# A change to a kernel

A Trainium2 kernel in raw Bass. Each change is traced through the code before it is run; then its result is given, and at the end why.

## The inputs

From the reference program:

~~~python
D_MODEL = 1024
BATCH = 1
SEQ = 128
DEPTH = 2
DEC_BATCH = 1
DEC_SEQ = 256
PAST_LEN = 128
GRID_W = 64
RW_HEADS = 4
RW_N = 64
RW_W = RW_HEADS * RW_N
RW_LORA_W = 64
RW_LORA_A = 64
RW_LORA_G = 128
RW_DIR = RW_LORA_W + RW_LORA_A + RW_LORA_G
RW_IN = 3 * RW_W + 2 * RW_DIR
RW_GN_EPS = 64e-5
GLA_HEADS = 4
GLA_DK = 32
GLA_DV = 64
GLA_QK = GLA_HEADS * GLA_DK
GLA_W = GLA_HEADS * GLA_DV
GLA_LORA = 16
GLA_DIR = GLA_LORA + GLA_W
GLA_IN = 2 * GLA_QK + GLA_W + 2 * GLA_DIR
GLA_TAU = 16.0
GLA_CHUNK = 64
DIFF_HEADS = 4
DIFF_D = 64
DIFF_W = DIFF_HEADS * 2 * DIFF_D
DIFF_IN = 3 * DIFF_W
Q_BLOCK = 128
ROPE_BASE = 10000.0
MIX_W = RW_W + GLA_W + DIFF_W
IN_W = RW_IN + GLA_IN + DIFF_IN
D_FF = 2816
N_MOD = 9
LN_EPS = 1e-5
NORM_EPS = 1e-6
ALPHA = (2 * DEPTH) ** 0.25
BETA = (8 * DEPTH) ** -0.25
F32 = jnp.float32
kernel_name = 'hybrid_rwkv7_gla_diffattn_dit_step'
~~~

The reference program's inputs, by name, type and shape:

~~~text
x_prompt: float32 [1, 128, 1024]
x_sample: float32 [1, 256, 1024]
state_rwkv: float32 [1, 2, 2, 4, 64, 64]
state_gla: float32 [1, 2, 2, 4, 32, 64]
cache_diff_k: float32 [1, 2, 128, 4, 128]
cache_diff_v: float32 [1, 2, 128, 4, 128]
c: float32 [1, 1024]
c_ctx: float32 [1024]
w_ada: float32 [2, 1024, 9216]
b_ada: float32 [2, 9216]
ln_g: float32 [2, 3, 1024]
ln_b: float32 [2, 3, 1024]
ffn_w_gate: float32 [2, 2, 1024, 2816]
ffn_w_up: float32 [2, 2, 1024, 2816]
ffn_w_down: float32 [2, 2, 2816, 1024]
w_in: float32 [2, 1024, 3872]
w_out: float32 [2, 1024, 1024]
rw_mu: float32 [2, 2, 1280]
rw_k_k: float32 [2, 256]
rw_k_a: float32 [2, 256]
rw_w0: float32 [2, 2, 256]
rw_w_up: float32 [2, 2, 64, 256]
rw_a0: float32 [2, 2, 256]
rw_a_up: float32 [2, 2, 64, 256]
rw_g_up: float32 [2, 2, 128, 256]
rw_r_k: float32 [2, 2, 4, 64]
rw_gn_g: float32 [2, 2, 256]
rw_gn_b: float32 [2, 2, 256]
gla_a_up: float32 [2, 2, 16, 128]
gla_a_b: float32 [2, 2, 128]
gla_gn_g: float32 [2, 64]
diff_lam: float32 [2, 4, 64]
diff_gn_g: float32 [2, 128]
~~~

## The kernel

This version passes the check below. Parts that the changes do not touch are left out, as marked.

~~~python
import math
from contextlib import ExitStack
import numpy as np
import concourse.bass as bass
from concourse import mybir
F32 = mybir.dt.float32
I32 = mybir.dt.int32
FR = mybir.dt.float32r
ALU = mybir.AluOpType
ACT = mybir.ActivationFunctionType
AX = mybir.AxisListType.X
P = 128
# ... lines 13 to 15 left out
GROUPS = 3
TOK = GROUPS * P
# ... lines 18 to 23 left out
RW_W = 256
# ... lines 25 to 28 left out
GLA_DK = 32
GLA_LORA = 16
GLA_TAU = 16.0
# ... lines 32 to 36 left out
LN_EPS = 1e-5
NORM_EPS = 1e-6
RW_GN_EPS = 64e-5
DECAY = -math.exp(-0.5)
CHUNK = 64
WPAD = TOK + 3
WIN = slice(1, WPAD - 1)
GLA_HALVES = (64, 32, 16)
GLA_BASE = 16
GLA_CLAMP = 80.0
# ... lines 47 to 61 left out
def pcol(g):
    return 1 + P * g + (g > 0)
# ... lines 64 to 135 left out
class Line:
    def __init__(self, eng, sem):
        self.eng, self.sem, self.n = eng, sem, 0
    def step(self, ins):
        ins.then_inc(self.sem, 1)
        self.n += 1
    def settle(self):
        self.eng.wait_ge(self.sem, self.n)
    def link(self, ins):
        self.step(ins)
        self.settle()
# ... lines 147 to 157 left out
def trunk_kernel(nc, x_in, c_in, consts, weights, w_ad, par_in, ln_in, row_in, bgate_in, rw_state_in, gla_state_in,
                 kc_in, vc_in, y_out, rw_out, gla_out, k_out, v_out, dumps=None):
    with ExitStack() as ctx:
        def sb(name, shape):
            return ctx.enter_context(nc.sbuf_tensor(name, shape, F32))
        every = []
        def sem(name, lasting=False):
            s = ctx.enter_context(nc.semaphore(name))
            if not lasting:
                every.append(s)
            return s
        ps = [ctx.enter_context(nc.psum_tensor(f"bank{i}", [P, 512], F32)) for i in range(8)]
# ... lines 170 to 189 left out
        arena, arena_r = with_rounded("arena", [P, 23660])
        def con(name):
            return const[:, CONST[name]]
        ident = con("ident")
# ... lines 194 to 227 left out
        psh = put(10 * WPAD).rearrange("p (i t) -> p i t", i=10)
# ... lines 229 to 238 left out
        praw = put(10 * WPAD).rearrange("p (i t) -> p i t", i=10)
# ... lines 240 to 255 left out
        gz = put(2 * TOK).rearrange("p (d t) -> p d t", d=2)
        ge = put(2 * TOK).rearrange("p (d t) -> p d t", d=2)
# ... lines 258 to 272 left out
        kr = put(2 * 2 * 2 * WPAD).rearrange("p (d i s t) -> p d i s t", d=2, i=2, s=2)
        be = put(2 * 2 * WPAD).rearrange("p (d i t) -> p d i t", d=2, i=2)
        kh = put(2 * 2 * WPAD).rearrange("p (d i t) -> p d i t", d=2, i=2)
        vt = put(GROUPS * RW_W).rearrange("p (g n) -> p g n", g=GROUPS)
# ... lines 277 to 280 left out
        def wide():
            return put(2 * WPAD).rearrange("p (i t) -> p i t", i=2)
        pp, kk, kn, rkd = wide(), wide(), wide(), wide()
        put.at = 0
        sw, sa, cs = wide(), wide(), wide()
# ... lines 286 to 292 left out
        put.at = ffn_mark + 2 * WPAD
# ... lines 294 to 296 left out
        assert put.at <= ffn_mark + 10 * WPAD
# ... lines 298 to 309 left out
        assert put.at <= ffn_mark + 10 * WPAD
# ... lines 311 to 319 left out
        att_max = small[:, 20:24].rearrange("p (b c) -> p b c", b=2)
        att_r = small[:, 24:28].rearrange("p (b c) -> p b c", b=2)
        att_sum = small[:, 28:52].rearrange("p (u c) -> p u c", c=2)
        diff_ss = small[:, 52:64]
        gla_ss = small[:, 64:88]
        gn_mean = small[:, 88:112]
# ... lines 326 to 332 stand in the diff
        y_stored = sem("y_stored", True)
        par_loaded = sem("par_loaded", True)
        lnrow_loaded = sem("lnrow_loaded", True)
        gate_bias_loaded = sem("gate_bias_loaded", True)
        meeting = sem("meeting")
        mods_done = sem("mods_done")
# ... lines 339 to 407 left out
        rw_loaded = sem("rw_loaded", True)
        gla_silu = sem("gla_silu")
        gla_var = sem("gla_var")
        gla_std = sem("gla_std")
        squares = sem("squares")
# ... lines 413 to 418 stand in the diff
        lora_mm = sem("lora_mm")
        rates_ready = sem("rates_ready")
        cum_ready = sem("cum_ready")
        decay_exp = sem("decay_exp")
        decay_used = sem("decay_used")
# ... lines 424 to 478 left out
        with nc.Block() as block:
            @block.scalar
            def _(sc):
                sc.dma_start(silu_c[:, :, :], c_in).then_inc(x_loaded, 16)
                sc.dma_start(const[:, :], consts).then_inc(x_loaded, 16)
                sc.dma_start(x[:, :, :], x_in).then_inc(x_loaded, 16)
                sc.wait_ge(x_loaded, 16 * FIRST_DMAS)
# ... lines 486 to 492 stand in the diff
                def _(sp):
                    rounds = N_CHUNKS // RING
                    def load(n, slot):
                        sp.dma_start(ring[:, slot, :], weights[l, n]).then_inc(arrived[slot], 16)
                    for s in range(RING):
# ... lines 498 to 506 left out
                def _(pe):
                    def chunk(n, turn=0):
                        pe.wait_ge(arrived[n % RING], 16 * (n // RING + 1) + 16 * turn)
                    def modulation(j):
# ... lines 511 to 524 left out
                        for i in range(16):
                            if i % 4 == 0:
                                pe.wait_ge(mod_row_ready, 4 * j + i // 4 + 1)
                            mm = pe.matmul(ps[6][:, 2 * i:2 * i + 2], mod_row[0:2, i * P:i * P + P], ident[0:2, 0:2],
# ... lines 529 to 537 left out
                    def turn_x(j):
                        for k in range(KT):
# ... lines 540 to 542 left out
                            for g in range(GROUPS):
                                if k == 0 and j > 0:
                                    pe.wait_ge(x_ready, GROUPS * (j - 1) + g + 1)
                                mm = pe.transpose(bank[:, g * P:g * P + P], x[:, g, k * P:k * P + P], ident)
# ... lines 547 to 653 left out
                    def attention():
                        for u in range(8):
                            src = (qd if u < 4 else kd)[:, u % 4, P:TOK]
                            pe.matmul(ps[u][:, 0:LAT], con("rope_rot"), src, start=True, stop=True).then_inc(rope_mm, 1)
# ... lines 658 to 671 left out
                        def turn(u):
# ... lines 673 to 675 left out
                            for b in range(1 if u < HEADS else 3):
                                mm = pe.transpose(ps[6][:, b * P:b * P + P], att[:, u % 2, b * P:b * P + P], ident)
# ... lines 678 to 695 left out
                    def gla():
# ... lines 697 to 712 left out
                        for d in range(2):
                            for g in range(GROUPS):
                                mm = pe.transpose(ps[6 + d][:, g * P:g * P + P], g_kl[:, d, g * P:g * P + P], ident)
                            mm.then_inc(gla_keys_mm, 1)
                        pe.wait_ge(gla_keysT, 2)
                        for i in range(GROUPS):
                            for d in range(2):
# ... lines 720 to 733 left out
                                                   skip_group_check=True)
                                mm.then_inc(gla_out_mm, 1)
                                if i < 2:
                                    if i == 1:
                                        pe.wait_ge(gla_state, d + 1)
# ... lines 739 to 756 stand in the diff
                                    mm = pe.matmul(ps[4 * d + 2 * i + part][:, 0:WPAD - 2],
                                                   rw_up[lo:lo + 64, d, i * P:i * P + P],
                                                   psh[lo:lo + 64, 8 + d, WIN], start=True, stop=True)
                            mm.then_inc(lora_mm, 1)
                        for d in range(2):
                            pe.wait_ge(bonus_in, d + 1)
                            for g in range(GROUPS):
                                for i in range(2):
                                    mm = pe.matmul(ps[4 * d][:, 4 * g:4 * g + 4], rkd[:, i, pcol(g):pcol(g) + P],
                                                   r_k[:, d, i, :], start=(i == 0), stop=(i == 1))
                            mm.then_inc(bonus_mm, 1)
                    def rwkv_units():
                        for i in range(GROUPS):
                            for d in range(2):
                                t = slice(pcol(ORDER[d][i]), pcol(ORDER[d][i]) + P)
# ... lines 772 to 780 left out
                            for d in range(2):
                                t = slice(pcol(ORDER[d][i]), pcol(ORDER[d][i]) + P)
# ... lines 783 to 787 left out
                                for hp in range(2):
                                    pe.transpose(ps[4 * d + 3][:, hp * P:hp * P + P], be[:, d, hp, t], ident)
                                    mm = pe.transpose(ps[4 * d + 3][:, 256 + hp * P:256 + hp * P + P], kh[:, d, hp, t], ident)
# ... lines 791 to 809 left out
                            for d in range(2):
                                g = ORDER[d][i]
                                pe.wait_ge(inv_ready, 2 * (RW_LEVELS * i + RW_LEVELS - 1) + d + 1)
                                for h in range(HEADS):
                                    v = vt[:, g, 64 * h:64 * h + 64]
# ... lines 815 to 818 left out
                            for s in range(2):
                                for d in range(2):
                                    lo = 64 * (s if d == 0 else 1 - s)
                                    t = slice(pcol(ORDER[d][i]) + lo, pcol(ORDER[d][i]) + lo + 64)
# ... lines 823 to 914 left out
                def _(sc):
                    own = Line(sc, line_s)
                    def round_unit(stretch, u, place, turn=0, du=0):
# ... lines 918 to 920 left out
                        sc.activation(place, unit_of(FIRST[stretch], u), ACT.Copy).then_inc(w_rounded, 1)
                    def modulation(j):
                        for b in range(4):
                            sc.wait_ge(mod_row_mm, 6 * j + b + 1)
                            sc.activation(mod_row[0:2, b * 512:b * 512 + 512], ps[b][0:2, :],
                                          ACT.Copy).then_inc(mod_row_ready, 1)
                    def gates(j):
                        for c in range(2):
                            for n in range(2):
                                sc.wait_ge(gate_wide, 4 * j + 2 * c + n + 1)
                                sc.activation(gate[:, c, n * 512:n * 512 + 512], ps[4 + 2 * c + n][:, :], ACT.Copy,
                                              scale=1.0 if j == 1 else 0.5).then_inc(gate_ready, 1)
                    def turn_x(j):
# ... lines 934 to 938 left out
                        for k in range(1, KT, 2):
                            sc.wait_ge(turned, KT * j + k + 1)
                            sc.activation(full[:, k, 0:P], ps[1][:, 0:P], ACT.Identity, bias=cond[:, k, 0:1],
                                          scale=cond[:, 8 + k, 0:1])
                            sc.activation(full[:, k, P:TOK], ps[1][:, P:TOK], ACT.Identity, bias=cond[:, k, 1:2],
                                          scale=cond[:, 8 + k, 1:2]).then_inc(turn_odd, 1)
                        for k in range(KT):
# ... lines 946 to 949 left out
                            sc.activation(h_hi[:, k, :], full[:, k, :], ACT.Copy).then_inc(h_rounded, 1)
# ... lines 951 to 969 left out
                    def norm(j):
                        sc.wait_ge(stats_ready, j + 1)
                        sc.activation(ln_r[:, :, 0], ln_mv[:, :, 1], ACT.Sqrt, bias=eps_col[:, 0:1]).then_inc(std_ready, 1)
                        sc.wait_ge(rstd_ready, j + 1)
                        for g in range(GROUPS):
                            sc.activation(x[:, g, :], x[:, g, :], ACT.Identity, bias=ln_r[:, g, 2:3],
                                          scale=ln_r[:, g, 1:2]).then_inc(normed, 1)
                    def project():
# ... lines 978 to 993 left out
                        sc.activation(adT[0:64, :], ps[0][0:64, 0:TOK], ACT.Copy).then_inc(feat_out, 1)
                        for i in range(2 * N_FEAT):
# ... lines 996 to 1001 left out
                            if i < 10:
                                sc.activation(praw[:, i, 1:1 + P], bank[:, 0:P], ACT.Copy)
                                out = praw[:, i, pcol(1):pcol(1) + LAT]
                                src, scale = bank[:, P:TOK], 1.0
                            elif i < 12:
                                out, src, scale = (qg, bank[:, 0:TOK], GLA_DK ** -0.5) if i == 10 else (kg, bank[:, 0:TOK], 1.0)
                            elif i < 20:
                                out, src, scale = (qd if i < 16 else kd)[:, i % 4, :], bank[:, 0:TOK], 1.0
                            sc.activation(out, src, ACT.Copy, scale=scale).then_inc(feat_out, 1)
                        for u in range(GROUPS * N_TOKM):
# ... lines 1012 to 1019 left out
                            sc.activation(out, ps[(2 if q % 2 else 5) + g][:, 0:256], ACT.Copy).then_inc(tokm_out, 1)
                    def attention():
# ... lines 1022 to 1024 left out
                        sc.activation(lam4[:, 2:4], lam4[:, 0:2], ACT.Exp).then_inc(lam_exp, 1)
                        def exponents(u):
# ... lines 1027 to 1030 left out
                            for c in range(2):
                                ins = sc.activation(e_sb[:, u % 2, c, 0:n], ps[2 * (u % 3) + c][:, 0:n], ACT.Exp,
                                                    bias=att_max[:, u % 2, c:c + 1], scale=DIFF_D ** -0.5,
                                                    accum_out=att_sum[:, u, c:c + 1])
                            ins.then_inc(exp_done, 1)
                        def weights_out(u):
# ... lines 1037 to 1040 left out
                            sc.activation(attT[:, u % 2, 0:n], ps[6][:, 0:n], ACT.Copy).then_inc(weightsT_ready, 1)
                        def outputs(u):
# ... lines 1043 to 1046 left out
                            sc.activation(mixed[:, g, 512 + h * P:512 + h * P + P], ps[7][:, 0:P],
                                          ACT.Copy).then_inc(att_out, 1)
# ... lines 1049 to 1052 left out
                                weights_out(i - 2)
                            if i >= 3:
                                outputs(i - 3)
                        sc.wait_ge(att_var, 1)
                        sc.activation(diff_ss, diff_ss, ACT.Sqrt).then_inc(att_std, 1)
                        sc.wait_ge(stored, 32)
# ... lines 1059 to 1068 stand in the diff
                            sc.wait_ge(gla_dist, u + 1)
                            if u % GLA_LEVELS < GLA_LEVELS - 1:
                                own.link(sc.activation(g_exp[:, b, 0, :], g_dist[:, b, :], ACT.Abs))
                                sc.activation(g_exp[:, b, 0, :], g_exp[:, b, 0, :], ACT.Exp,
                                              scale=-1.0 / GLA_TAU).then_inc(gla_exp, 1)
                            else:
                                sc.activation(g_exp[:, b, 0, :], g_dist[:, b, :], ACT.Exp, scale=1.0 / GLA_TAU)
                                sc.activation(g_exp[:, b, 1, :], g_dist[:, b, :], ACT.Exp,
                                              scale=-1.0 / GLA_TAU).then_inc(gla_exp, 1)
                        for d in range(2):
                            sc.wait_ge(gla_last, d + 1)
                            sc.activation(g_e0[:, d, :], gb[:, d, :], ACT.Exp, scale=1.0 / GLA_TAU)
                            sc.activation(g_kl[:, d, :], g_kl[:, d, :], ACT.Exp, scale=1.0 / GLA_TAU).then_inc(gla_last_exp, 1)
                        for d in range(2):
                            sc.wait_ge(gla_keys_mm, d + 1)
                            sc.activation(g_klt[:, d, :], ps[6 + d][:, 0:TOK], ACT.Copy).then_inc(gla_keysT, 1)
                        for i in range(GROUPS):
                            for d in range(2):
                                sc.wait_ge(gla_out_mm, 2 * i + d + 1)
                                sc.activation(g_o[:, d, ORDER[d][i], :], ps[2 * (i % 2) + d][:, 0:GLA_W],
                                              ACT.Copy).then_inc(gla_out_read, 1)
                        sc.activation(gd[:, :, :, :], gd[:, :, :, :], ACT.Silu).then_inc(gla_silu, 1)
                        sc.wait_ge(gla_state, 2)
                        sc.dma_start(gla_out[l], g_st[:, :, 0, :]).then_inc(stored, 16)
                        sc.wait_ge(gla_var, 1)
                        sc.activation(gla_ss, gla_ss, ACT.Sqrt).then_inc(gla_std, 1)
# ... lines 1095 to 1112 stand in the diff
                                ins = sc.activation(sa[:, i, WIN], ps[4 * d + 2 * i + 1][:, 0:WPAD - 2], ACT.Sigmoid,
                                                    bias=a0[:, d, i:i + 1])
                            ins.then_inc(rates_ready, 1)
                            sc.wait_ge(cum_ready, d + 1)
                            sc.activation(pp[:, :, WIN], cs[:, :, WIN], ACT.Exp, scale=DECAY)
                            own.link(sc.activation(sw[:, :, WIN], sw[:, :, WIN], ACT.Exp, scale=DECAY))
                            sc.activation(cs[:, :, WIN], cs[:, :, WIN], ACT.Exp, scale=-DECAY).then_inc(decay_exp, 1)
                    def rwkv_units():
                        for i in range(GROUPS):
                            for d in range(2):
                                sc.wait_ge(raw_mm, 2 * i + d + 1)
                                sc.activation(bk[:, d, :], ps[4 * d + 3][:, :], ACT.Copy).then_inc(bk_ready, 1)
                            for v in range(1, RW_LEVELS):
                                for d in range(2):
                                    sc.wait_ge(lx_mm, 2 * ((RW_LEVELS - 1) * i + v - 1) + d + 1)
                                    sc.activation(wsb[:, d, :, :], ps[4 * d][:, :], ACT.Copy).then_inc(lx_ready, 1)
                    def rwkv_gates():
                        sc.dma_start(rw_out[l], st[:, :, 0, :]).then_inc(stored, 16)
                        for d in range(2):
                            for g in range(GROUPS):
                                sc.wait_ge(gates_mm, GROUPS * d + g + 1)
                                ins = sc.activation(ggate[:, d, g, :], ps[1 + 3 * d + g][:, 0:256], ACT.Copy)
                        ins.then_inc(gates_out, 1)
                        sc.wait_ge(rw_var, 1)
                        sc.activation(gn_var, gn_var, ACT.Sqrt).then_inc(rw_std, 1)
                        sc.wait_ge(stored, 64)
                    def mix_out():
                        for m in range(2):
                            round_unit("out", m, out_w_hi[:, m, :])
                        for k in range(1, KT, 2):
                            sc.wait_ge(mix_turned, k + 1)
                            sc.activation(mixT[:, k, :], ps[1][:, 0:TOK], ACT.Copy).then_inc(mix_odd, 1)
                        for k in range(KT):
# ... lines 1146 to 1149 left out
                            sc.activation(mixT_hi[:, k, :], mixT[:, k, :], ACT.Copy).then_inc(mix_rounded, 1)
# ... lines 1151 to 1180 left out
                def _(ve):
# ... lines 1182 to 1186 left out
                    def modulation(j):
                        ve.wait_ge(gate_bias_loaded, 16 * NMIX * l + 16 * (j + 1))
                        for n in range(2):
                            ve.wait_ge(mod_row_mm, 6 * j + 5 + n)
                            ins = ve.tensor_tensor(gate_row[:, n * 512:n * 512 + 512], ps[4 + n][0:2, :],
                                                   gate_row[:, n * 512:n * 512 + 512], ALU.add)
                        ins.then_inc(gate_row_ready, 1)
                        ve.wait_ge(mods_done, j + 1)
                        own.link(ve.tensor_tensor(cond[:, :, :], ps[6][:, 0:32].rearrange("p (i c) -> p i c", c=2),
                                                  b_mod[:, j, :].unsqueeze(2).to_broadcast([P, 16, 2]), ALU.add))
# ... lines 1197 to 1234 left out
                    def norm(j):
                        ve.wait_ge(acc_done, j + 1)
                        for g in range(GROUPS):
                            for n in range(2):
                                ins = ve.tensor_tensor(res_tmp[:, g, n * 512:n * 512 + 512], ps[2 + 2 * g + n][:, :],
                                                       gate[:, min(g, 1), n * 512:n * 512 + 512], ALU.mult)
                        ins.then_inc(acc_read, 1)
# ... lines 1242 to 1249 left out
                        for g in range(GROUPS):
                            ins = ve.bn_aggr(ln_mv[:, g, :], ln_stat[:, g, :])
                        ins.then_inc(stats_ready, 1)
# ... lines 1253 to 1281 left out
                    def attention():
# ... lines 1283 to 1326 left out
                        own.link(ve.reciprocal(diff_ss, diff_ss))
                        for u in range(GROUPS * HEADS):
                            part = mixed[:, u // HEADS, 512 + (u % HEADS) * P:512 + (u % HEADS) * P + P]
                            own.step(ve.scalar_tensor_tensor(part, part, diff_ss[:, u:u + 1], diff_gn, ALU.mult, ALU.mult))
                    def gla():
                        own.step(ve.memset(g_att[:, :, :, :], 0.0))
                        for d in range(2):
                            ve.wait_ge(gla_log_abs, d + 1)
                            own.link(ve.scalar_tensor_tensor(gz[:, d, :], gz[:, d, :], 0.0, ge[:, d, :], ALU.min, ALU.subtract))
                            a, b, keep = gb[:, d, :], gz[:, d, :], gla_keep[:, d, :]
# ... lines 1337 to 1339 left out
                        def distance(u):
# ... lines 1341 to 1347 left out
                            ins = ve.tensor_tensor(out, b, b[:, :, at:at + 1].to_broadcast([P, TOK // width, width]),
                                                   ALU.subtract)
                            if v == GLA_LEVELS - 1:
                                own.link(ins)
                                ins = ve.tensor_scalar(g_dist[:, u % 2, :], g_dist[:, u % 2, :], -GLA_CLAMP * GLA_TAU,
                                                       GLA_CLAMP * GLA_TAU, ALU.max, ALU.min)
                            ins.then_inc(gla_dist, 1)
                        def scale(u):
# ... lines 1356 to 1362 left out
                        def read(u):
                            d, v = u // GLA_LEVELS, u % GLA_LEVELS
                            mask = gla_base[:, d, :] if v == GLA_LEVELS - 1 else halves[:, 1 - d, GLA_HALVES[v].bit_length() - 1, :]
                            mask = mask.bitcast(I32).unsqueeze(1).to_broadcast([P, GROUPS, P])
                            ve.wait_ge(gla_att_mm, u + 1)
                            for h in range(HEADS):
                                own.step(ve.copy_predicated(g_att[:, d, h, :].rearrange("p (g t) -> p g t", g=GROUPS), mask,
                                                            ps[4 * (u % 2) + h][:, 0:TOK].rearrange("p (g t) -> p g t", g=GROUPS)))
                            own.settle()
# ... lines 1372 to 1374 left out
                        for u in range(n + 1):
                            if u + 1 < n:
                                distance(u + 1)
                            if u < n:
                                scale(u)
                            if u >= 1:
                                read(u - 1)
                        for d in range(2):
                            b = gb[:, d, :].rearrange("p (g t) -> p g t", g=GROUPS)
                            last = b[:, :, P - 1:P] if d == 0 else b[:, :, 0:1]
                            ve.tensor_tensor(g_kl[:, d, :].rearrange("p (g t) -> p g t", g=GROUPS),
                                             last.to_broadcast([P, GROUPS, P]), b, ALU.subtract).then_inc(gla_last, 1)
# ... lines 1387 to 1390 left out
                        for i in range(2):
                            for d in range(2):
                                ve.wait_ge(gla_state_mm, 2 * i + d + 1)
                                if i == 0:
                                    ve.tensor_tensor(g_st[:, d, 0, :], ps[4 + d][:, 0:GLA_W], con("gla_blk"),
                                                     ALU.mult).then_inc(gla_state, 1)
                                else:
                                    end = P * ORDER[d][i] + (P - 1 if d == 0 else 0)
                                    own.link(ve.tensor_tensor(g_sq[:, d, 0, :], ps[4 + d][:, 0:GLA_W], con("gla_blk"), ALU.mult))
# ... lines 1400 to 1410 left out
                        own.link(ve.reciprocal(gla_ss, gla_ss))
                        own.link(ve.tensor_tensor(o, o, gla_ss.unsqueeze(2).to_broadcast(heads), ALU.mult))
                        own.link(ve.tensor_tensor(o, o, row("gla_g").unsqueeze(1).to_broadcast(heads), ALU.mult))
                        ve.wait_ge(gla_silu, 1)
                        own.link(ve.tensor_tensor(g_o[:, :, :, :], g_o[:, :, :, :], gd[:, :, :, :], ALU.mult))
                        own.step(ve.tensor_tensor(mixed[:, :, 256:512], g_o[:, 0, :, :], g_o[:, 1, :, :], ALU.add))
                    def rwkv():
                        own.step(ve.memset(st[:, :, 0, :], 0.0))
                        own.step(ve.tensor_scalar(ka1, prm("k_a"), -1.0, 1.0, ALU.mult, ALU.add))
                        for i in range(2):
                            own.step(ve.tensor_scalar(kn[:, i, WIN], psh[:, 4 + i, WIN], prm("k_k")[:, i:i + 1], None, ALU.mult))
                        own.settle()
# ... lines 1423 to 1433 stand in the diff
                            for i in range(2):
                                a, b, keep = cs[:, i, WIN], sw[:, i, WIN], rw_keep[:, d, WIN]
                                if d == 1:
                                    a, b, keep = a[:, ::-1], b[:, ::-1], keep[:, ::-1]
                                own.step(ve.tensor_tensor_scan(a, keep, b, 0.0, ALU.mult, ALU.add))
                            own.settle()
                            ve.tensor_tensor(sw[:, :, WIN], cs[:, :, WIN], sw[:, :, WIN], ALU.subtract).then_inc(cum_ready, 1)
                            for i in range(2):
                                own.step(ve.tensor_scalar(kn[:, i, WIN], sa[:, i, WIN], prm("k_a")[:, i:i + 1], ka1[:, i:i + 1],
                                                          ALU.mult, ALU.add))
# ... lines 1444 to 1449 stand in the diff
                            own.step(ve.tensor_tensor(kh[:, d, :, WIN], kn[:, :, WIN], cs[:, :, WIN], ALU.mult))
                            own.step(ve.tensor_tensor(be[:, d, :, WIN], sa[:, :, WIN], cs[:, :, WIN], ALU.mult))
                            own.step(ve.tensor_tensor(kr[:, d, :, 0, WIN], kk[:, :, WIN], sw[:, :, WIN], ALU.mult))
                            own.step(ve.tensor_tensor(kr[:, d, :, 1, WIN], r_, pp[:, :, WIN], ALU.mult))
                            for g in range(GROUPS):
                                first = pcol(g) + (CHUNK - 1 if d == 0 else 0)
                                own.step(ve.tensor_copy(pend[:, d, :, 2 * g:2 * g + 2], pp[:, :, first:first + CHUNK + 1:CHUNK]))
                            own.settle()
                            ve.wait_ge(bonus_mm, d + 1)
                            own.link(ve.tensor_copy(bonus[:, 12 * d:12 * d + 12], ps[4 * d][:, 0:12]))
                            ve.sem_inc(decay_used, 1)
                    def rwkv_units():
                        for i in range(GROUPS):
                            for d in range(2):
                                ve.wait_ge(prod_mm, 2 * i + d + 1)
                                mask = rw_mask[:, d, :].unsqueeze(1).to_broadcast([P, 2, 256])
                                for h in range(HEADS):
                                    own.step(ve.tensor_tensor(m4[:, d, h, :].rearrange("p (s n) -> p s n", s=2),
                                                              ps[4 * d + h][:, :].rearrange("p (s n) -> p s n", s=2), mask,
                                                              ALU.mult))
                                own.settle()
                                ve.sem_inc(prod_ready, 1)
                            for d in range(2):
                                ve.wait_ge(raw_mm, 2 * i + d + 1)
                                for h in range(2):
                                    own.step(ve.tensor_copy(am[:, d, h::2, :], ps[4 * d + h][:, 0:256].rearrange(
                                        "p (h n) -> p h n", h=2)))
                                own.settle()
                                wide = [P, HEADS, P]
                                m0 = halves[:, d, 0, :].unsqueeze(1).to_broadcast(wide)
                                m0t = halves[:, 1 - d, 0, :].unsqueeze(1).to_broadcast(wide)
                                one = ident.unsqueeze(1).to_broadcast(wide)
                                own.step(ve.tensor_tensor(xz[:, 0, d, :, :], m4[:, d, :, 0:P], m0t, ALU.mult))
                                own.step(ve.tensor_tensor(xz[:, 1, d, :, :], am[:, d, :, :], m0, ALU.mult))
                                own.settle()
                                own.step(ve.tensor_tensor(xz[:, 0, d, :, :], one, xz[:, 0, d, :, :], ALU.subtract))
                                ve.tensor_tensor(xz[:, 1, d, :, :], one, xz[:, 1, d, :, :], ALU.subtract).then_inc(inv_ready, 1)
                            for v in range(1, RW_LEVELS):
                                for d in range(2):
# ... lines 1489 to 1491 left out
                                    for s in range(n):
                                        ins = ve.tensor_tensor(xz[:, s, d, :, :], xz[:, s, d, :, :],
                                                               ps[4 * d + 1 + s][:, :].rearrange("p (h n) -> p h n", h=HEADS),
                                                               ALU.subtract)
                                    ins.then_inc(inv_ready, 1)
                            for s in range(2):
# ... lines 1498 to 1506 left out
                                for d in range(2):
# ... lines 1508 to 1511 left out
                                    blk = con("ones_blk").unsqueeze(1).to_broadcast([P, 2, P])
# ... lines 1513 to 1516 left out
                                    for hp in range(2):
                                        own.step(ve.tensor_scalar(state[:, hp * P:hp * P + P], stmp[:, d, hp * P:hp * P + P],
                                                                  pend[:, d, hp, 2 * g + c:2 * g + c + 1], None, ALU.mult))
                                    own.settle()
# ... lines 1521 to 1523 left out
                    def rwkv_gates():
# ... lines 1525 to 1529 left out
                        own.link(ve.tensor_tensor(y, y, gn_mean.unsqueeze(2).to_broadcast(heads), ALU.subtract))
# ... lines 1531 to 1533 left out
                        for d in range(2):
                            own.step(ve.tensor_tensor(
                                gtmp2[:, d, :, :].rearrange("p g (h n) -> p (g h) n", h=HEADS),
                                vt[:, :, :].rearrange("p g (h n) -> p (g h) n", h=HEADS),
                                bonus[:, 12 * d:12 * d + 12].unsqueeze(2).to_broadcast([P, 12, 64]), ALU.mult))
                        ve.wait_ge(rw_std, 1)
                        own.link(ve.reciprocal(gn_var, gn_var))
                        own.link(ve.tensor_tensor(y, y, gn_var.unsqueeze(2).to_broadcast(heads), ALU.mult))
                        for d in range(2):
                            wide = [P, GROUPS, 256]
                            gain = row("gn_g")[:, 256 * d:256 * d + 256].unsqueeze(1).to_broadcast(wide)
                            shift = row("gn_b")[:, 256 * d:256 * d + 256].unsqueeze(1).to_broadcast(wide)
# ... lines 1546 to 1550 left out
                        own.step(ve.tensor_tensor(mixed[:, :, 0:256], yall[:, 0, :, :], yall[:, 1, :, :], ALU.add))
# ... lines 1552 to 1590 left out
                def _(po):
                    def norm(j):
                        for g in range(GROUPS):
                            po.wait_ge(scaled, GROUPS * j + g + 1)
                            po.tensor_tensor(x[:, g, :], x[:, g, :], lnrow[:, 1, :], ALU.add).then_inc(x_ready, 1)
                        if j < NMIX - 1:
                            po.dma_start(gate_row[:, :], bgate_in[l, :, j + 1, :]).then_inc(gate_bias_loaded, 16)
                        if j == 1:
                            po.wait_ge(x_ready, GROUPS * (j + 1))
                            po.dma_start(lnrow[:, :, :], ln_in[l, j + 1].partition_broadcast(P)).then_inc(lnrow_loaded, 16)
                    def rwkv_units():
                        for i in range(GROUPS):
                            for v in range(1, RW_LEVELS):
                                for d in range(2):
                                    if v == 1:
                                        po.wait_ge(inv_ready, 2 * RW_LEVELS * i + d + 1)
                                    else:
                                        po.wait_ge(lx_mm, 2 * ((RW_LEVELS - 1) * i + v - 2) + d + 1)
                                    po.tensor_tensor(off[:, d, :, :], am[:, d, :, :],
                                                     halves[:, d, v, :].unsqueeze(1).to_broadcast([P, HEADS, P]),
                                                     ALU.mult).then_inc(off_ready, 1)
                    po.dma_start(par[:, :], par_in[l]).then_inc(par_loaded, 16)
                    po.dma_start(wad[:, :, :], w_ad[l]).then_inc(par_loaded, 16)
                    po.dma_start(rows[:, :], row_in[l].partition_broadcast(P)).then_inc(par_loaded, 16)
                    po.dma_start(gate_row[:, :], bgate_in[l, :, 0, :]).then_inc(gate_bias_loaded, 16)
                    po.dma_start(kc, kc_in[l]).then_inc(par_loaded, 16)
                    po.dma_start(vc, vc_in[l]).then_inc(par_loaded, 16)
                    po.dma_start(lnrow[:, :, :], ln_in[l, 0].partition_broadcast(P)).then_inc(lnrow_loaded, 16)
                    meet = Meeting(po)
                    norm(0)
                    meet()
                    meet()
# ... lines 1623 to 1628 stand in the diff
                    po.dma_start(lnrow[:, :, :], ln_in[l, 1].partition_broadcast(P)).then_inc(lnrow_loaded, 16)
                    meet()
                    norm(1)
                    norm(2)
            for q in every:
                nc.gpsimd.sem_clear(q)
# ... lines 1635 to 1640 left out
def kernel(**inputs):
# ... lines 1642 to 1717 left out
    ins = {"x_in": xx, "c_in": cc, "consts": shape_constants(), "weights": weights, "w_ad": ad, "par_in": par,
# ... lines 1719 to 1738 left out
~~~

## The check

Each version is built for the chip and then run in the instruction-level simulator with its race detector on. The run must end, and the outputs must be finite and agree with the reference within bounds. A version can fail by a data race, a semaphore race, a deadlock, NaN or inf, wrong values, a read of memory that it has not written, or a refusal by the build. The simulator fills memory that was never written with NaN and refuses most reads of bytes that still belong to an earlier tile.

## Change 1, to the kernel above

~~~diff
--- before.py
+++ after.py
@@ -326,7 +326,7 @@
         gn_var = small[:, 112:136]
         bonus = small[:, 136:160]
         diff_gn = lnrow[:, 1, 0:P]
-        eps_col = sb("eps_col", [P, 1])
+        eps_col = sb("eps_col", [P, 2])
         arrived = [sem(f"arrived{s}") for s in range(RING)]
         used = sem("used")
         x_loaded = sem("x_loaded", True)
@@ -413,6 +413,7 @@
         norm_mm = sem("norm_mm")
         norm_sq = sem("norm_sq")
         norm_root = sem("norm_root")
+        kk_ready = sem("kk_ready")
         values_mm = sem("values_mm")
         values_out = sem("values_out")
         lora_in = sem("lora_in")
@@ -486,7 +487,8 @@
                 sc.activation(silu_c[:, :, :], silu_c[:, :, :], ACT.Silu)
             @block.vector
             def _(ve):
-                ve.memset(eps_col[:, :], LN_EPS)
+                ve.memset(eps_col[:, 0:1], LN_EPS)
+                ve.memset(eps_col[:, 1:2], -0.5)
         with nc.Fori(0, DEPTH) as l:
             with nc.Block() as block:
                 @block.sync
@@ -739,18 +741,20 @@
                                     pe.matmul(ps[4 + d][:, 0:GLA_W], g_klt[:, d, t], vg[:, g, :], start=True,
                                               stop=True).then_inc(gla_state_mm, 1)
                     def rwkv():
+                        for g in range(GROUPS):
+                            for i in range(2):
+                                mm = pe.transpose(ps[6 + g // 2][:, g % 2 * 256 + i * P:g % 2 * 256 + i * P + P],
+                                                  psh[:, 6 + i, pcol(g):pcol(g) + P], ident)
+                        mm.then_inc(values_mm, 1)
                         pe.wait_ge(squares, 1)
                         for i in range(2):
-                            mm = pe.matmul(ps[i][:, 0:WPAD - 2], con("ones_blk"), kk[:, i, WIN], start=True, stop=True)
+                            mm = pe.matmul(ps[4 + i][:, 0:WPAD - 2], con("ones_blk"), kk[:, i, WIN], start=True, stop=True)
                         mm.then_inc(norm_mm, 1)
-                        for g in range(GROUPS):
-                            for i in range(2):
-                                mm = pe.transpose(ps[2 + g][:, i * P:i * P + P], psh[:, 6 + i, pcol(g):pcol(g) + P], ident)
-                        mm.then_inc(values_mm, 1)
-                        pe.wait_ge(norm_sq, 1)
-                        pe.wait_ge(values_out, 1)
-                        pe.wait_ge(lora_in, 1)
-                        for d in range(2):
+                        for d in range(2):
+                            pe.wait_ge(lora_in, d + 1)
+                            if d == 1:
+                                pe.wait_ge(norm_sq, 1)
+                                pe.wait_ge(values_out, 1)
                             for i in range(2):
                                 for part in range(2):
                                     lo = 64 * part
@@ -1059,10 +1063,12 @@
                     def gla():
                         for d in range(2):
                             sc.wait_ge(gla_log_mm, d + 1)
-                            own.link(sc.activation(gz[:, d, :], ps[6 + d][:, 0:TOK], ACT.Identity,
+                            own.step(sc.activation(gz[:, d, :], ps[6 + d][:, 0:TOK], ACT.Identity,
                                                    bias=prm("gla_b")[:, d:d + 1]))
-                            own.link(sc.activation(ge[:, d, :], gz[:, d, :], ACT.Abs))
-                            own.link(sc.activation(ge[:, d, :], ge[:, d, :], ACT.Exp, scale=-1.0))
+                        own.settle()
+                        own.link(sc.activation(ge[:, :, :], gz[:, :, :], ACT.Abs))
+                        own.link(sc.activation(ge[:, :, :], ge[:, :, :], ACT.Exp, scale=-1.0))
+                        for d in range(2):
                             sc.activation(ge[:, d, :], ge[:, d, :], ACT.Ln, bias=1.0).then_inc(gla_log_abs, 1)
                         for u in range(2 * GLA_LEVELS):
                             b = u % 2
@@ -1095,18 +1101,17 @@
                         sc.wait_ge(stored, 48)
                     def rwkv():
                         for d in range(2):
-                            sc.activation(psh[0:64, 8 + d, WIN], psh[0:64, 8 + d, WIN], ACT.Tanh)
-                            ins = sc.activation(psh[:, d, WIN], psh[:, d, WIN], ACT.Sigmoid)
-                        ins.then_inc(lora_in, 1)
+                            sc.activation(psh[0:64, 8 + d, WIN], psh[0:64, 8 + d, WIN], ACT.Tanh).then_inc(lora_in, 1)
+                        for d in range(2):
+                            sc.activation(psh[:, d, WIN], psh[:, d, WIN], ACT.Sigmoid)
                         sc.wait_ge(values_mm, 1)
                         for g in range(GROUPS):
-                            ins = sc.activation(vt[:, g, :], ps[2 + g][:, 0:256], ACT.Copy)
+                            ins = sc.activation(vt[:, g, :], ps[6 + g // 2][:, g % 2 * 256:g % 2 * 256 + 256], ACT.Copy)
                         ins.then_inc(values_out, 1)
-                        sc.wait_ge(norm_sq, 1)
-                        sc.activation(sw[:, :, WIN], sw[:, :, WIN], ACT.Sqrt).then_inc(norm_root, 1)
                         for d in range(2):
                             sc.wait_ge(lora_mm, d + 1)
-                            sc.wait_ge(decay_used, d + 1)
+                            if d == 1:
+                                sc.wait_ge(decay_used, 1)
                             for i in range(2):
                                 sc.activation(sw[:, i, WIN], ps[4 * d + 2 * i][:, 0:WPAD - 2], ACT.Sigmoid,
                                               bias=w0[:, d, i:i + 1])
@@ -1423,11 +1428,8 @@
                         ve.tensor_tensor(kk[:, :, WIN], kn[:, :, WIN], kn[:, :, WIN], ALU.mult).then_inc(squares, 1)
                         ve.wait_ge(norm_mm, 1)
                         for i in range(2):
-                            ins = ve.tensor_scalar(sw[:, i, WIN], ps[i][:, 0:WPAD - 2], 1e-24, None, ALU.max)
+                            ins = ve.tensor_scalar(pp[:, i, WIN], ps[4 + i][:, 0:WPAD - 2], 1e-24, None, ALU.max)
                         ins.then_inc(norm_sq, 1)
-                        ve.wait_ge(norm_root, 1)
-                        own.link(ve.reciprocal(sw[:, :, WIN], sw[:, :, WIN]))
-                        ve.tensor_tensor(kk[:, :, WIN], kn[:, :, WIN], sw[:, :, WIN], ALU.mult).then_inc(decay_used, 1)
                         k_, r_ = psh[:, 4:6, WIN], psh[:, 2:4, WIN]
                         for d in range(2):
                             ve.wait_ge(rates_ready, d + 1)
@@ -1444,6 +1446,7 @@
                             own.settle()
                             own.link(ve.tensor_tensor(kn[:, :, WIN], kn[:, :, WIN], k_, ALU.mult))
                             ve.tensor_tensor(rkd[:, :, WIN], r_, kn[:, :, WIN], ALU.mult).then_inc(bonus_in, 1)
+                            ve.wait_ge(kk_ready, 1)
                             own.step(ve.tensor_tensor(sa[:, :, WIN], sa[:, :, WIN], kk[:, :, WIN], ALU.mult))
                             own.settle()
                             ve.wait_ge(decay_exp, d + 1)
@@ -1623,6 +1626,11 @@
                     po.dma_start(g_st[:, :, 1, :], gla_state_in[l]).then_inc(gla_loaded, 16)
                     meet()
                     po.dma_start(st[:, :, 1, :], rw_state_in[l]).then_inc(rw_loaded, 16)
+                    po.wait_ge(norm_sq, 1)
+                    po.tensor_tensor(pp[:, :, WIN], pp[:, :, WIN], eps_col[:, 1:2].unsqueeze(1).to_broadcast([P, 2, WPAD - 2]),
+                                     ALU.pow).then_inc(norm_root, 1)
+                    po.wait_ge(norm_root, 1)
+                    po.tensor_tensor(kk[:, :, WIN], kn[:, :, WIN], pp[:, :, WIN], ALU.mult).then_inc(kk_ready, 1)
                     meet()
                     rwkv_units()
                     meet()
~~~

### Trace

1. The diff, hunk by hunk.
 - `eps_col` grows from [P, 1] to [P, 2].
 - A semaphore `kk_ready` is added, cleared with `every`.
 - Setup: Vector memsets column 0 to LN_EPS and column 1 to -0.5.
 - PE `rwkv`: value transposes move first, into ps[6] (g = 0, 1) and ps[7] (g = 2). Norm matmuls move from ps[0], ps[1] to ps[4], ps[5]. Lora waits become `lora_in` d+1, with `norm_sq` and `values_out` only at d = 1.
 - Scalar `gla`: Abs and Exp now cover both directions at once, over `gz` and `ge`.
 - Scalar `rwkv`: `lora_in` is raised after each Tanh, `vt` is read from ps[6]/ps[7], the Sqrt is dropped, and `decay_used` is waited only at d = 1 with value 1.
 - Vector `rwkv`: the clamped norm goes to `pp` from ps[4], ps[5]; the reciprocal and the `kk` product are dropped; a `kk_ready` wait is added before `sa * kk`.
 - Pool: waits `norm_sq`, does `pp = pow(pp, -0.5)`, then `kk = kn * pp`, and increments `kk_ready`.

2. `eps_col`. Growth is 4 bytes per partition. The printed user is `bias=eps_col[:, 0:1]` in `norm`, which still reads LN_EPS. Column 1 is written by `ve.memset(eps_col[:, 1:2], -0.5)` in the setup block, whose `nc.Block()` is left before the Pool code of the layer block. The new name has a writer.

3. PSUM on PE. Do the transposes fit? g = 0: ps[6] columns 0..255; g = 1: ps[6] 256..511; g = 2: ps[7] 0..255. Each is within 512 fp32. Transposes use one matmul each with no accumulation, so neighbours sharing ps[6] do not disturb one another. Scalar reads `ps[6 + g // 2][:, g % 2 * 256 ...]`, the same places, after `values_mm` 1, which is on the last transpose; the Trainium skill says matmuls complete in program order. Norm in ps[4], ps[5] has WPAD - 2 = 385 columns, which fits.

4. Lora banks. d = 0: ps[0], ps[1], ps[2], ps[3], none touched by norm or values now. d = 1: ps[4], ps[5], ps[6], ps[7]. Before these, `norm_sq` 1 says Vector has read ps[4] and ps[5], and `values_out` 1 comes on the last of three in-order Scalar reads of ps[6]/ps[7]. The bonus for d = 0 lands in ps[0] after `bonus_in` 1, which follows `rates_ready` 1, so Scalar has read ps[0]. For d = 1 it lands in ps[4] after `bonus_in` 2, which follows `rates_ready` 2. The banks close.

5. `lora_in` counts. Tanh d = 0 gives 1, Tanh d = 1 gives 2; PE waits 1 then 2. The matmul of d reads rows 0..63 and 64..127 of `psh[.., 8 + d, WIN]`; the Tanh covers 0..63 and the other rows were already read unmodified. The Sigmoid on `psh[:, d]` is no longer covered by `lora_in`; its reader is in the gate matmuls, in left-out lines, after further Scalar work and `meet()` calls. Nothing printed contradicts it.

6. Scalar `gla`. Two Identity writes are stepped, then settled; Abs reads both halves, linked; Exp linked; Ln per d gives `gla_log_abs` 1, 2. Vector writes `gz[:, 0, :]` after count 1, when the Abs that reads `gz` has long settled. Ln for d = 1 touches only `ge[:, 1, :]`. This closes.

7. `decay_used`. Before, Vector raised it once up front and once per d; now `ve.sem_inc(decay_used, 1)` runs at the end of each d. Scalar at d = 1 waits 1, met only by the increment after d = 0, which follows the last reads of `sw`, `sa`, `cs`, `pp` in that trip. At d = 0 Scalar writes `sw` without a wait, and that is harmless because the norm no longer lives in `sw`. It does mean Scalar is tied neither to `norm_sq` nor to `kk_ready` there.

8. Pool operands. Both inputs of each instruction are SBUF, so the PSUM ban is kept. `ALU.pow` on Pool: the Trainium skill does not say whether it is allowed. The `pp` self-dependency is awaited through `norm_root` 1, whose only increment is the pow. `norm_sq` 1 is on the second Vector write of `pp`, completing in order. No cycle: Pool needs Vector's `norm_sq`, and that needs PE's `norm_mm`, which needs `squares`.

9. Is `kn` still intact when Pool reads it? Pool: `po.tensor_tensor(kk[:, :, WIN], kn[:, :, WIN], pp[:, :, WIN], ALU.mult).then_inc(kk_ready, 1)`. Vector at d = 0, after `norm_sq`, goes:
 - `ve.wait_ge(rates_ready, 1)`
 - the two scans, `own.settle()`
 - `cs - sw` into `sw`, `cum_ready` to 1
 - `ve.tensor_scalar(kn[:, i, WIN], sa..., ka1..., ...)` for i = 0, 1, overwriting `kn`
 - `kn * k_` into `kn`
 - `rkd`, `bonus_in` to 1
 - only then `ve.wait_ge(kk_ready, 1)`.
 Can any earlier wait imply that Pool is done? `rates_ready` 1 comes from Scalar after `lora_mm` 1, which comes from PE after `lora_in` 1. At d = 0 PE skips `norm_sq` and `values_out`. None of these waits on `norm_root` or `kk_ready`. The own-line waits count Vector alone. So Vector's write of `kn` and Pool's read of `kn` are unordered. The removed `kk` product stood on Vector itself before this loop, and its order went with it.

10. Are the left-out lines able to close that? Vector's lines from the `squares` product through the `kn` writes are all printed, as diff context followed by printed code, with no gap. The `kk_ready` wait stands after the write. The race is visible in full.

11. Does `pp` have the same trouble? After `sc.wait_ge(cum_ready, d + 1)`, Scalar does `sc.activation(pp[:, :, WIN], cs[:, :, WIN], ACT.Exp, scale=DECAY)`. At d = 0 `cum_ready` is 1 before Vector's `kk_ready` wait. Pool may still be in `pow(pp)` or reading `pp` for `kk`. Scalar has no wait on `norm_root` or `kk_ready`, so this write is also unordered with Pool's accesses. `pp` is a second race. By contrast `kk` itself is safe: Vector's `sa * kk` waits `kk_ready` 1, and PE's read of squares in `kk` ended before `norm_mm`, upstream of `norm_sq`.

12. Weighing. The lack of order is certain in the code: Pool's read of `kn` against Vector's overwrite, and Pool's use of `pp` against Scalar's Exp, both in d = 0 of the first layer. Whether the actual timing would also corrupt values depends on Pool's pace, but a race detector judges the order, not the luck. A refusal of `ALU.pow` on Pool is the one possible earlier failure, with nothing to support it. The expected failure is a data race on `pp` or `kn`.

Verdict before the run: it fails with a data race (chance of passing: 4 in 100).

### Result

The version failed with a data race.

~~~text
RaceCondition: Single-core race (core 0)
WRITE(arena) without proper synchronization with prior op WRITE(arena) which is Pool instruction #19, but this WRITE is only synchronized with Pool instructions through #17.
Prior Instruction I-6390 :  PL TensorTensor wait:S[norm_sq]>=1 out=[dt.float32@arena_set+19559:[[23660, 128], [387, 2], [1, 385]]] in=[dt.float32@arena_set+19559:[[23660, 128], [387, 2], [1, 385]], dt.float32@eps_col_set+1:[[2, 128], [0, 2], [0, 385]]] op=AluOpType.pow  update:S[norm_root]++1
Current Instruction I-4548 : ACT Activation wait:S[cum_ready]>=1 out=[dt.float32@arena_set+19559:[[23660, 128], [387, 2], [1, 385]]] in=[dt.float32@arena_set+1549:[[23660, 128], [387, 2], [1, 385]], 0, -0.6065306597126334, 0] func=ActivationFunctionType.Exp 
~~~

## Trying a fix

Step 11 found this race: I-6390 is the Pool `pow` writing `pp`, and I-4548 the Scalar Exp held only by `cum_ready` 1. Step 9's `kn` race has the same root, so one `kk_ready` wait before Vector's `cum_ready` increment orders both writes.

~~~diff
--- before.py
+++ after.py
@@ -1440,4 +1440,5 @@
                                 own.step(ve.tensor_tensor_scan(a, keep, b, 0.0, ALU.mult, ALU.add))
                             own.settle()
+                            ve.wait_ge(kk_ready, 1)
                             ve.tensor_tensor(sw[:, :, WIN], cs[:, :, WIN], sw[:, :, WIN], ALU.subtract).then_inc(cum_ready, 1)
                             for i in range(2):
@@ -1447,5 +1448,4 @@
                             own.link(ve.tensor_tensor(kn[:, :, WIN], kn[:, :, WIN], k_, ALU.mult))
                             ve.tensor_tensor(rkd[:, :, WIN], r_, kn[:, :, WIN], ALU.mult).then_inc(bonus_in, 1)
-                            ve.wait_ge(kk_ready, 1)
                             own.step(ve.tensor_tensor(sa[:, :, WIN], sa[:, :, WIN], kk[:, :, WIN], ALU.mult))
                             own.settle()
~~~

Vector now passes `kk_ready` 1 before it raises `cum_ready` and before it overwrites `kn`, so Scalar's Exp into `pp` also follows Pool's product. Pool needs only `norm_sq`, raised by Vector earlier, so no cycle forms and no count or space changes. The remaining risks are the values of `ALU.pow` on Pool and a fault later in the kernel that the first one hid; both look small. Chance of passing: 87 in 100.

The patched version passed the check.

The run confirms that one `kk_ready` wait suffices for the check; the patched version was not run on a chip. The patch cures the fault and keeps Pool's `pow`. It gives up the overlap of Pool's work with Vector's subtraction into `sw`; the scans may still overlap. The forecast's "Pool needs only `norm_sq`" is too narrow: Pool also passes its meetings and waits for `norm_root`, which its own `pow` raises.

## Why change 1 failed

The rule is that engines are ordered only by semaphores, which the Trainium skill (the architecture page) states. Sharing `norm_sq` as an ancestor gives Scalar and Pool no order between what each does afterwards.

Before the change the norm stood in `sw`, so Scalar's Exp into `pp` met no earlier user in this computation. The `kk` product stood on Vector ahead of its `kn` writes.

A chip would be exposed too: an early Exp can be overwritten by the pow or feed the `kk` product. Whether that goes wrong on a given run was not tested.

The trace in hindsight. The forecast of a data race was right, and deciding steps 9 and 11 hold. The message names only the pair of step 11; the `kn` race of step 9 was not reported, and the patched version orders it as well, because `ve.wait_ge(kk_ready, 1)` now precedes the `kn` writes in both trips, and at d = 1 it is already met. Step 5 leaned on left-out lines for the reader of the Sigmoid. Step 8 left `ALU.pow` on Pool open; the build accepts it and the simulator executed it in the patched version, which does not settle the chip's behaviour.

To carry over. When a computation moves to another engine, list every later write to its inputs, and every later access to its scratch and its result. Check that each comes after a wait that cannot pass until the moved instruction has completed, directly or through a chain of waits; a wait on a shared ancestor is not enough.
